# Latent attention: half of the key projections moved from before the score loop into it, with projection tiles renumbered to match

A Trainium2 kernel in raw Bass, reviewed for correctness before it was run.

## The reference

~~~python
import jax, jax.numpy as jnp
from jax import lax
import numpy as np
D_MODEL = 1024
BATCH = 1
SEQ = 512
DEPTH = 2
CHUNK = 64
SUB = 8
EPS = 1e-6
D_FF = 4 * D_MODEL
HALF_MIX = D_MODEL // 2
HG_DK = 128
HG_HEADS = HALF_MIX // 128
HG_DV = HALF_MIX // HG_HEADS
HG_KD = HG_HEADS * HG_DK
HG_VD = HG_HEADS * HG_DV
GLA_HEADS = HALF_MIX // 128
GLA_DV = HALF_MIX // GLA_HEADS
GLA_DK = GLA_DV // 2
GLA_KD = GLA_HEADS * GLA_DK
GLA_VD = GLA_HEADS * GLA_DV
GLA_GATE_RANK = 16
GLA_GATE_TEMP = 16.0
EVEN_SPLITS = (HG_KD, HG_KD, HG_VD, HG_VD, GLA_KD, GLA_KD, GLA_VD, GLA_VD, GLA_GATE_RANK)
EVEN_IN = 2 * HG_KD + 2 * HG_VD + 2 * GLA_KD + 2 * GLA_VD + GLA_GATE_RANK
EVEN_MIX = HG_VD + GLA_VD
MLA_HEADS = D_MODEL // 128
MLA_Q_RANK = 3 * D_MODEL // 8
MLA_KV_RANK = D_MODEL // 4
MLA_NOPE = 128
MLA_ROPE = 64
MLA_V = 128
ODD_SPLITS = (MLA_Q_RANK, MLA_KV_RANK, MLA_ROPE)
ODD_IN = MLA_Q_RANK + MLA_KV_RANK + MLA_ROPE
ROPE_THETA = 10000.0
Q_BLOCK = 128
MAX_POS_OFFSET = 8192
N_EVEN = (DEPTH + 1) // 2
N_ODD = DEPTH // 2
kernel_name = 'hybrid_hgrn2_gla_mla_trunk'
def split_cols(a, sizes):
    parts, start = [], 0
    for size in sizes:
        parts.append(a[..., start:start + size])
        start += size
    return parts
def rmsnorm(x, g):
    xf = x.astype(jnp.float32)
    y = xf * lax.rsqrt(jnp.mean(xf * xf, axis=-1, keepdims=True) + EPS)
    return (y * g.astype(jnp.float32)).astype(x.dtype)
def chunk_gated_linear_attention(q, k, v, log_g):
    B, T, H, DK = q.shape
    DV = v.shape[-1]
    NC, NS = T // CHUNK, CHUNK // SUB
    out_dtype = v.dtype
    f32 = jnp.float32
    def blocks(a):
        return a.astype(f32).reshape(B, NC, NS, SUB, H, a.shape[-1]).transpose(0, 4, 1, 2, 3, 5)
    q, k, v, lg = blocks(q), blocks(k), blocks(v), blocks(log_g)
    b = jnp.cumsum(lg.reshape(B, H, NC, CHUNK, DK), axis=3).reshape(B, H, NC, NS, SUB, DK)
    r = b[..., -1, :]
    tri = jnp.tril(jnp.ones((SUB, SUB), dtype=bool))[:, :, None]
    dd = b[..., :, None, :] - b[..., None, :, :]
    decay_diag = jnp.exp(jnp.where(tri, dd, -jnp.inf))
    a_diag = jnp.einsum('bhcitsd,bhcisd->bhcits', q[..., :, None, :] * decay_diag, k)
    qo = q[..., None, :] * jnp.exp(jnp.minimum(b[..., None, :] - r[:, :, :, None, None, :, :], 0.0))
    ko = k * jnp.exp(r[..., None, :] - b)
    before = (jnp.arange(NS)[None, :] < jnp.arange(NS)[:, None]).astype(f32)
    a_off = jnp.einsum('bhcitjd,bhcjsd->bhcitjs', qo, ko) * before[:, None, :, None]
    eye = jnp.eye(NS, dtype=f32)[:, None, :, None]
    a_full = (a_off + a_diag[..., :, :, None, :] * eye).reshape(B, H, NC, CHUNK, CHUNK)
    qc, kc, vc, bc = (a.reshape(B, H, NC, CHUNK, a.shape[-1]) for a in (q, k, v, b))
    o_intra = jnp.einsum('bhcts,bhcsv->bhctv', a_full, vc)
    last = bc[..., -1, :]
    kv = jnp.einsum('bhcsd,bhcsv->bhcdv', kc * jnp.exp(last[..., None, :] - bc), vc)
    def carry_state(state, inp):
        decay, kv_c = inp
        return decay[..., None] * state + kv_c, state
    _, s_prev = lax.scan(carry_state, jnp.zeros((B, H, DK, DV), f32),
                         (jnp.moveaxis(jnp.exp(last), 2, 0), jnp.moveaxis(kv, 2, 0)))
    s_prev = jnp.moveaxis(s_prev, 0, 2)
    o_inter = jnp.einsum('bhctd,bhcdv->bhctv', qc * jnp.exp(bc), s_prev)
    o = (o_intra + o_inter).transpose(0, 2, 3, 1, 4).reshape(B, T, H, DV)
    return o.astype(out_dtype)
def hgrn2_gla_mixer(h, w_in, lb, w_gate, b_gate, hg_norm, gla_norm, w_out):
    B, T, _ = h.shape
    f32 = jnp.float32
    hq, hf, hi, hg, gq, gk, gv, gr, ga = split_cols(h @ w_in, EVEN_SPLITS)
    def heads(a, n):
        return a.reshape(B, T, n, -1)
    forget = lb + (1.0 - lb) * jax.nn.sigmoid(hf.astype(f32))
    o_a = chunk_gated_linear_attention(heads(hq, HG_HEADS), heads(1.0 - forget, HG_HEADS),
                                       heads(hi, HG_HEADS), heads(jnp.log(forget), HG_HEADS))
    o_a = rmsnorm(o_a, hg_norm).reshape(B, T, HG_VD) * jax.nn.silu(hg)
    log_alpha = jax.nn.log_sigmoid((ga @ w_gate + b_gate).astype(f32)) / GLA_GATE_TEMP
    o_b = chunk_gated_linear_attention(heads(gq * GLA_DK ** -0.5, GLA_HEADS), heads(gk, GLA_HEADS),
                                       heads(gv, GLA_HEADS), heads(log_alpha, GLA_HEADS))
    o_b = rmsnorm(o_b, gla_norm).reshape(B, T, GLA_VD) * jax.nn.silu(gr)
    return jnp.concatenate([o_a, o_b], axis=-1) @ w_out
def rope(x, cos, sin):
    half = x.shape[-1] // 2
    x1 = x[..., :half].astype(jnp.float32)
    x2 = x[..., half:].astype(jnp.float32)
    return jnp.concatenate([x1 * cos - x2 * sin, x2 * cos + x1 * sin], axis=-1).astype(x.dtype)
def chunk_causal_attention(q_nope, q_rope, k_nope, k_rope, v):
    B, T, H, _ = q_nope.shape
    NB = T // Q_BLOCK
    scale = (MLA_NOPE + MLA_ROPE) ** -0.5
    key_chunk = jnp.arange(T) // CHUNK
    def one_block(inp):
        qn, qr, blk = inp
        s = (jnp.einsum('bqhd,bkhd->bhqk', qn, k_nope)
             + jnp.einsum('bqhd,bkd->bhqk', qr, k_rope)).astype(jnp.float32) * scale
        q_chunk = (blk * Q_BLOCK + jnp.arange(Q_BLOCK)) // CHUNK
        s = jnp.where(key_chunk[None, :] <= q_chunk[:, None], s, -jnp.inf)
        p = jax.nn.softmax(s, axis=-1).astype(v.dtype)
        return jnp.einsum('bhqk,bkhv->bqhv', p, v)
    def qblocks(a):
        return a.reshape(B, NB, Q_BLOCK, H, a.shape[-1]).transpose(1, 0, 2, 3, 4)
    out = lax.map(one_block, (qblocks(q_nope), qblocks(q_rope), jnp.arange(NB)))
    return out.transpose(1, 0, 2, 3, 4).reshape(B, T, H * MLA_V)
def mla_mixer(h, positions, w_in, q_norm, w_uq, kv_norm, w_ukv, w_out):
    B, T, _ = h.shape
    c_q, c_kv, k_rope = split_cols(h @ w_in, ODD_SPLITS)
    q = (rmsnorm(c_q, q_norm) @ w_uq).reshape(B, T, MLA_HEADS, MLA_NOPE + MLA_ROPE)
    kv = (rmsnorm(c_kv, kv_norm) @ w_ukv).reshape(B, T, MLA_HEADS, MLA_NOPE + MLA_V)
    q_nope, q_rope = q[..., :MLA_NOPE], q[..., MLA_NOPE:]
    k_nope, v = kv[..., :MLA_NOPE], kv[..., MLA_NOPE:]
    inv_freq = ROPE_THETA ** (-jnp.arange(0, MLA_ROPE, 2, dtype=jnp.float32) / MLA_ROPE)
    ang = positions.astype(jnp.float32)[..., None] * inv_freq
    cos, sin = jnp.cos(ang), jnp.sin(ang)
    q_rope = rope(q_rope, cos[:, :, None, :], sin[:, :, None, :])
    k_rope = rope(k_rope, cos, sin)
    return chunk_causal_attention(q_nope, q_rope, k_nope, k_rope, v) @ w_out
def sq_relu_mlp(h, w1, w2):
    return jnp.square(jax.nn.relu(h @ w1)) @ w2
def setup_inputs(seed: int = 0) -> dict:
    key = jax.random.key(seed)
    ks = jax.random.split(key, 18)
    f32 = jnp.float32
    def dense(k, shape):
        return jax.random.normal(k, shape, f32) * shape[-2] ** -0.5
    def gain(k, shape):
        return 1.0 + 0.02 * jax.random.normal(k, shape, f32)
    x = jax.random.normal(ks[0], (BATCH, SEQ, D_MODEL), f32)
    offset = jax.random.randint(ks[1], (BATCH, 1), 0, MAX_POS_OFFSET, dtype=jnp.int32)
    positions = offset + jnp.arange(SEQ, dtype=jnp.int32)[None, :]
    return {
        'x': x,
        'positions': positions,
        'norm_gains': gain(ks[2], (DEPTH, 4, D_MODEL)),
        'ev_w_in': dense(ks[3], (N_EVEN, D_MODEL, EVEN_IN)),
        'hg_lb_table': 0.5 * jax.random.normal(ks[4], (N_EVEN + 1, HG_KD), f32),
        'gla_w_gate': dense(ks[5], (N_EVEN, GLA_GATE_RANK, GLA_KD)),
        'gla_b_gate': 0.1 * jax.random.normal(ks[6], (N_EVEN, GLA_KD), f32),
        'hg_out_norm': gain(ks[7], (N_EVEN, HG_DV)),
        'gla_out_norm': gain(ks[8], (N_EVEN, GLA_DV)),
        'ev_w_out': dense(ks[9], (N_EVEN, EVEN_MIX, D_MODEL)),
        'od_w_in': dense(ks[10], (N_ODD, D_MODEL, ODD_IN)),
        'mla_q_norm': gain(ks[11], (N_ODD, MLA_Q_RANK)),
        'mla_w_uq': dense(ks[12], (N_ODD, MLA_Q_RANK, MLA_HEADS * (MLA_NOPE + MLA_ROPE))),
        'mla_kv_norm': gain(ks[13], (N_ODD, MLA_KV_RANK)),
        'mla_w_ukv': dense(ks[14], (N_ODD, MLA_KV_RANK, MLA_HEADS * (MLA_NOPE + MLA_V))),
        'od_w_out': dense(ks[15], (N_ODD, MLA_HEADS * MLA_V, D_MODEL)),
        'mlp_w1': dense(ks[16], (DEPTH, D_MODEL, D_FF)),
        'mlp_w2': dense(ks[17], (DEPTH, D_FF, D_MODEL)),
    }
def reference(x, positions, norm_gains, ev_w_in, hg_lb_table, gla_w_gate, gla_b_gate,
              hg_out_norm, gla_out_norm, ev_w_out, od_w_in, mla_q_norm, mla_w_uq,
              mla_kv_norm, mla_w_ukv, od_w_out, mlp_w1, mlp_w2):
    lb_all = jnp.cumsum(jax.nn.softmax(hg_lb_table.astype(jnp.float32), axis=0), axis=0)[:N_EVEN]
    for l in range(DEPTH):
        h = rmsnorm(x, norm_gains[l, 0])
        if l % 2 == 0:
            e = l // 2
            m = hgrn2_gla_mixer(h, ev_w_in[e], lb_all[e], gla_w_gate[e], gla_b_gate[e],
                                hg_out_norm[e], gla_out_norm[e], ev_w_out[e])
        else:
            o = l // 2
            m = mla_mixer(h, positions, od_w_in[o], mla_q_norm[o], mla_w_uq[o],
                          mla_kv_norm[o], mla_w_ukv[o], od_w_out[o])
        x = x + rmsnorm(m, norm_gains[l, 1])
        h = rmsnorm(x, norm_gains[l, 2])
        x = x + rmsnorm(sq_relu_mlp(h, mlp_w1[l], mlp_w2[l]), norm_gains[l, 3])
    return x
_drawn_inputs = setup_inputs
def setup_inputs(seed=0):
    import zlib
    import numpy as np
    out = dict(_drawn_inputs(seed))
    spreads = {}
    factors = {'hg_out_norm': 5.228, 'gla_out_norm': 5.345, 'mla_q_norm': 8.0, 'mla_kv_norm': 4.675}
    for name, (base, spread) in spreads.items():
        noise = np.random.default_rng([zlib.crc32(name.encode()), seed]).standard_normal(out[name].shape)
        drawn = base * np.exp(spread * noise) if base else spread * noise
        out[name] = __import__('jax').numpy.asarray(drawn.astype(out[name].dtype))
    for name, factor in factors.items():
        out[name] = (out[name] * factor).astype(out[name].dtype)
    return out
~~~

## The kernel before

This version passed the check below.

Parts that the change does not touch are left out, as marked.

~~~python
from contextlib import ExitStack
import concourse.bass as bass
from concourse import mybir
ALU = mybir.AluOpType
ACT = mybir.ActivationFunctionType
F32 = mybir.dt.float32
F32R = mybir.dt.float32r
I32 = mybir.dt.int32
AX_X = mybir.AxisListType.X
P = 128
T = 512
D = 1024
KD = D // P
NT = T // P
F = 4 * D
GROUPS = F // D
EPS = 1e-6
EXP_MAX = -87.0
HEADS = 4
GLA_DK = 64
GATE_RANK = 16
GATE_TEMP = 16.0
LEVELS = 7
PAIRS = 7
STEPS = [(0, 1), (2, 3), (4, 5), (6,)]
Q_RANK_T, KV_RANK_T = 3, 2
MLA_HEADS = 8
NOPE, ROPE, VDIM = 128, 64, 128
SCALE = float(NOPE + ROPE) ** -0.5
MASKED = -1e30
ODD = 704
HQ, HF, HI, HG, GQ, GK, GV, GR, GA = 0, 512, 1024, 1536, 2048, 2304, 2560, 3072, 3584
V_LB, V_BG, V_HGN, V_GLN, V_QN, V_KVN, V_ROWS = 64, 72, 74, 75, 76, 79, 81
STAGE, SPLIT = 2, 4
PHASES = 4
UNIT = KD * P
TWO_PI_A, TWO_PI_B, TWO_PI_C = 6.28125, 0.0019350051879882812, 3.0199159819567e-07
MAGIC = 12582912.0
PI_IN = 3.1415925
def trunk(nc, x, positions, norm_gains, ev_w_in, hg_lb_table, gla_w_gate, gla_b_gate, hg_out_norm,
          gla_out_norm, ev_w_out, od_w_in, mla_q_norm, mla_w_uq, mla_kv_norm, mla_w_ukv, od_w_out,
          mlp_w1, mlp_w2, rope_const, out):
    PACKS = [("gla", 0), ("gla", 1), ("hg", 0), ("hg", 1), ("hg", 2), ("hg", 3)]
    HEAD = [4, 5, 6, 7, 0, 1, 2, 3]
    PACK_OF = [0, 0, 1, 1, 2, 3, 4, 5]
    FIRST = [0, 2, 4, 5, 6, 7]
# ... lines 47 to 62 left out
    GATES = [(), (), (0,), (1,), (2, 3), (), (4, 5, 6), (7,)]
    SLOTS = []
    late = []
    for st in range(8):
# ... lines 67 to 74 left out
        if st == 7:
            todo += [(None, None)] * 2
        long_ = [i for i, (tile, col) in enumerate(todo) if col is not None or tile is None]
        n = len(long_)
        shares = [late] + [groups[a * len(groups) // n:(a + 1) * len(groups) // n] for a in range(n)]
        late = shares.pop()
        its_at = [[] for _ in todo]
        for a in range(1, n):
            i = long_[a]
            while i + 1 < len(todo) and todo[i + 1][1] is None and (todo[i + 1][0] or "z")[0] == "w":
                i += 1
            its_at[i] = items[(a - 1) * len(items) // (n - 1):a * len(items) // (n - 1)]
        for i, (tile, col) in enumerate(todo):
            a = long_.index(i) if i in long_ else None
            its = its_at[i]
            SLOTS.append((tile, col, its, [] if a is None else shares[a],
                          st if i == len(todo) - 1 and st < 6 else None))
    SLOTS += [(None, None, [], late, None)] + [(None, None, [], [], None)] * 5
    OUTPUTS, SQUARES, SUMS, MIXES = [[[] for _ in SLOTS] for _ in range(4)]
    pending = [[] for _ in range(4)]
    for i, (tile, col, _, groups, _) in enumerate(SLOTS):
        if col is not None or tile is None:
            OUTPUTS[i] = pending.pop(0)
            pending.append([])
# ... lines 99 to 106 left out
    for o in range(8):
        gap = min(square_slot[o + 1] - square_slot[o], 3)
        gate = [i for i, slot_ in enumerate(SLOTS) if slot_[0] == ("g", o)][0]
        MIXES[max(square_slot[o] + gap, gate)].append(o)
        SUMS[square_slot[o] + gap - 1].append(o)
    def rows(w, c0, c1):
# ... lines 113 to 118 left out
    ring = {"base": 0, "ext": 0}
    def add_tile(name, unit=None):
        tile_no[name] = len(tile_no)
        if unit is not None:
# ... lines 123 to 132 left out
    w = ev_w_in[0]
    add_tile(("ga", 0), add_unit(("ga", 0), [((KD, GATE_RANK), 0, GATE_RANK, rows(w, GA, GA + GATE_RANK))]))
    for tile, col, *_ in SLOTS:
        if tile is not None:
            add_tile(tile, None if col is None else add_unit(tile, [((KD, P), 0, P, rows(w, col, col + P))]))
    def add_out(name, w, pairs_):
        w = w.rearrange("(k p) c -> p k c", p=P)
# ... lines 140 to 143 left out
        for i in (0, 1):
            add_tile((name, 0, i))
        for t in range(NT):
            add_tile((name, 1, t))
    add_out("eo", ev_w_out[0], [2, 3, 0, 1])
    def add_mlp(layer):
        for g in range(GROUPS):
            for m in range(2 * KD):
                gains = [gain_col(layer, 2, 2 * (m % 4)), gain_col(layer, 2, 2 * (m % 4) + 1)] if m < KD else None
                add_unit(("mlp", layer, g, m), None, gains, "ext" if m // 4 % 2 else "base")
                add_tile(("mlp", layer, g, m))
    add_mlp(0)
    w = od_w_in[0].rearrange("(k p) c -> p k c", p=P)
    QC, KVC, RC = Q_RANK_T * P, KV_RANK_T * P, ROPE
    SIDE = P + ROPE
# ... lines 159 to 161 left out
                 [gain_col(1, 0, 2 * kp), gain_col(1, 0, 2 * kp + 1)])
    for kq in range(2):
        k = slice(4 * kq, 4 * kq + 4)
        add_unit(("ob", kq), [((4, SIDE), 0, P, w[:, k, 2 * P:3 * P]), ((4, SIDE), P, SIDE, w[:, k, QC + KVC:ODD])],
                 [gain_col(1, 0, 4 * kq + j) for j in range(4)], "ext")
    for t in range(NT):
        add_tile(("oa", t))
    for t in range(NT):
        add_tile(("ob", t))
    w = mla_w_ukv[0].rearrange("(k p) (h c) -> k p h c", p=P, c=NOPE + VDIM)
    RH = ROPE // 2
    def add_kv(what, c0):
        for g in range(2):
            u = add_unit((what, g), [((KV_RANK_T, 4 * P), None, k, w_kv[k, :, 4 * g:4 * g + 4, c0:c0 + P])
                                     for k in range(KV_RANK_T)], [V_KVN, V_KVN + 1])
            for j in range(4):
                add_tile((what, g, j), u)
    def add_q(a):
        c = 2 * a * (NOPE + ROPE)
        u = add_unit(("qr", a), [((Q_RANK_T, P), hh * ROPE, (hh + 1) * ROPE,
                                  rows(w_q, c + hh * 192 + NOPE, c + (hh + 1) * 192)) for hh in range(2)], q_gains)
        add_tile(("qr", a), u)
        u = add_unit(("qn", a), [((Q_RANK_T, 2 * P), hh * P, (hh + 1) * P, rows(w_q, c + hh * 192, c + hh * 192 + NOPE))
                                 for hh in range(2)], q_gains)
        add_tile(("qn", a, 0), u)
        add_tile(("qn", a, 1), u)
    w_kv, w_q = w, mla_w_uq[0]
    q_gains = [V_QN + k for k in range(Q_RANK_T)]
    add_kv("mv", NOPE)
    add_q(0)
    add_kv("mk", 0)
    for a in range(1, MLA_HEADS // 2):
        add_q(a)
    add_out("oo", od_w_out[0], range(4))
    add_mlp(1)
    n_units = len(units)
    loaded = []
    for u, (loads, _) in enumerate(units):
        loaded.append((loaded[u - STAGE] if u >= STAGE else 0) + 16 * (1 if loads is None else len(loads)))
    def unit_size(u):
        loads = units[u][0]
        return UNIT if loads is None else loads[0][0][0] * loads[0][0][1]
    with ExitStack() as ctx:
        def sb(name, shape, dt=F32, scope=ctx):
            return scope.enter_context(nc.sbuf_tensor(name, shape, dt))
        def sem(name):
            return ctx.enter_context(nc.semaphore(name))
        xr = sb("xr", [P, KD, T])
        h_hi = sb("h_hi", [P, KD, T], F32R)
# ... lines 211 to 248 left out
        with ExitStack() as s3:
# ... lines 250 to 259 left out
            mask_k = sb("mask_k", [P, P], F32R, s3)
            stat = sb("stat", [P, 4, 4 * MLA_HEADS], F32, s3)
        with ExitStack() as s4:
            wx = sb("wx", [P, SPLIT, 2, UNIT], F32R, s4)
# ... lines 264 to 271 left out
        GATE_SLOTS = 6
# ... lines 273 to 281 left out
        def key(h):
            if h < MLA_HEADS - 2:
                return a_hi[:, KV_RANK_T + h, :], a_lo[:, KV_RANK_T + h, :]
            if h == MLA_HEADS - 2:
                return h_hi[:, KD - 1, :], h_lo[:, KD - 1, :]
            return k_last[:, 0, :], k_last[:, 1, :]
# ... lines 288 to 290 left out
        ROPE_ROWS = [slice(0, ROPE), slice(ROPE, 2 * ROPE)]
        C_KV, C_Q, C_KR = 0, KV_RANK_T * P, (KV_RANK_T + Q_RANK_T) * P
        bank = [ctx.enter_context(nc.psum_tensor(f"bank{b}", [P, T], F32)) for b in range(2)]
        pp = [ctx.enter_context(nc.psum_tensor(f"pp{b}", [P, 8, P], F32)) for b in range(2)]
        po = ctx.enter_context(nc.psum_tensor("po", [P, T], F32))
        misc = ctx.enter_context(nc.psum_tensor("misc", [P, T], F32))
# ... lines 297 to 320 left out
        x_new = [sem(f"x_new{j}") for j in range(PHASES + 1)]
        turned, x_high, x_split = [[None if j == PHASES - 1 else sem(f"{what}{j}") for j in range(PHASES + 1)]
                                   for what in ("turned", "x_high", "x_split")]
        START = PHASES
        first_done = {j: sem(f"first_done{j}") for j in (0, 2)}
# ... lines 326 to 420 left out
        AHEAD, IDLE_SLOT = 5, 38
        EO, OO = unit_no[("eo", 0, 2)], unit_no[("oo", 0, 0)]
        LAST_EARLY = EO + SPLIT
        MLP = [(tile_no[("mlp", l, 0, 0)], unit_no[("mlp", l, 0, 0)], 1 + 2 * l) for l in range(2)]
# ... lines 425 to 501 left out
        def _(pool):
# ... lines 503 to 511 left out
            for lv in range(2, LEVELS):
                L = 64 >> lv
# ... lines 514 to 521 left out
            for p in range(len(PACKS)):
                pool.wait_ge(b_ready, p + 1)
                for lv in range(LEVELS + 1):
# ... lines 525 to 527 left out
                    L = 64 >> lv
                    if lv < LEVELS:
                        ref = halves(b_sb[:, :], L)[:, :, 0, L - 1:L]
                    else:
                        L = P // 2
# ... lines 533 to 581 left out
        def _(act):
# ... lines 583 to 586 left out
            def first_norm():
# ... lines 588 to 605 left out
                split_high(act, 3)
            def pump(u):
                v = u + SPLIT
                split_high(act, v, free=tile_of_unit[u])
# ... lines 610 to 662 left out
            def sigmoid(t, clamped, ready):
# ... lines 664 to 666 left out
                nc.scalar.activation(t, t, ACT.Exp, scale=-1.0).then_inc(ready, 1)
            def evacuate(what, i):
                n = tile_no[(what, i)]
                ps = bank[n % 2][:, :]
# ... lines 671 to 756 left out
            def mlp(layer):
# ... lines 758 to 761 left out
                def group(i, last):
                    for m in range(2 * KD):
                        n, u = n0 + m, u0 + m + AHEAD
                        wait_tile(act, n, i)
                        late = last and m + AHEAD >= 2 * KD
                        if m < KD:
                            if m >= 2:
# ... lines 769 to 776 left out
                        if not late:
                            split_high(act, u, i)
                        elif layer == 0 and m < 2 * KD - 1:
                            split_high(act, next_u + m + AHEAD - 2 * KD)
                        if m < KD:
                            act.wait_ge(hid_f32[layer], m + 1 + KD * i)
                            nc.scalar.copy(a_hi[:, m, :], tmp[:, m % 2, :]).then_inc(hid_high[layer], 1)
                        elif last and m >= KD + NT and layer == 0:
                            token_high(j, m - KD - NT)
                            if m == 2 * KD - 1:
# ... lines 787 to 810 left out
            QW = 1.0 / (Q_RANK_T * P * SCALE ** 2)
            for t in range(NT):
# ... lines 813 to 823 left out
                if t >= 2:
                    kv_hi(t - 2)
            split_high(act, unit_no[("mv", 0)])
            for t in range(NT):
                n, c = tile_no[("ob", t)], slice(t, t + 1)
# ... lines 829 to 844 left out
                if t < 3:
                    split_high(act, unit_no[("mv", 0)] + t + 1)
            for g in range(2):
                for j in range(4):
                    n = tile_no[("mv", g, j)]
                    wait_tile(act, n)
                    nc.scalar.activation(v_tok[:, j, g * T:(g + 1) * T], bank[n % 2][:, :], ACT.Copy).then_inc(vt_ready, 1)
                    if g == 0 and j < 2:
                        q_hi(2 + j)
                pump(unit_no[("mv", g)])
            def query_high(h):
                n = tile_no[("qn", h // 2, h % 2)]
                wait_tile(act, n)
                nc.scalar.activation(query(h)[0], bank[n % 2][:, :], ACT.Copy).then_inc(qn_high, 1)
            def key_high(h):
                n = tile_no[("mk", h // 4, h % 4)]
                wait_tile(act, n)
                nc.scalar.activation(key(h)[0], bank[n % 2][:, :], ACT.Copy).then_inc(kt_high, 1)
            def rope_high(a):
                act.wait_ge(qr_sum, a + 1)
                for hh in range(2):
                    r = ROPE_ROWS[hh]
                    nc.scalar.copy(q_rope[r, a % 2, hh, :], q_sum_f32[r, :]).then_inc(qr_high, 1)
            def att_out(h):
                act.wait_ge(pv_done, h + 1)
                nc.scalar.copy(a_hi[:, h, :], po[:, :]).then_inc(att_high, 1)
            pump(unit_no[("qr", 0)])
            query_high(0)
            query_high(1)
            pump(unit_no[("qn", 0)])
            for h in range(MLA_HEADS):
                key_high(h)
                if h == 4:
                    rope_high(0)
                if h == 5:
                    pump(unit_no[("mk", 0)])
            pump(unit_no[("mk", 1)])
            for j in range(4 * MLA_HEADS + 2):
                if j < 4 * MLA_HEADS:
                    width = (j % 4 + 1) * P
                    act.wait_ge(nmax_ready, j + 1)
                    nc.scalar.activation(prob[:, j % 3, 0:width], s_bank[j % 3][:, 0:width], ACT.Exp,
                                         bias=stat[:, 3, j:j + 1], scale=r_q[:, j % 4:j % 4 + 1],
                                         accum_out=stat[:, 1, j:j + 1]).then_inc(prob_exp, 1)
                if j >= 2:
                    i = j - 2
                    h, qb = divmod(i, 4)
                    act.wait_ge(pt_done, i + 1)
                    if qb == 0 and h >= 2:
                        act.wait_ge(pv_done, h - 1)
                    nc.scalar.copy(turned_probs(h)[:, 0:qb + 1, qb * P:(qb + 1) * P],
                                   t_bank[i % 2][:, 0:qb + 1, :]).then_inc(pt_ready, 1)
                a, step = j // 8 + 1, j % 8
                if a < MLA_HEADS // 2:
                    if step == 1:
                        pump(unit_no[("qr", a)])
                    elif step == 4:
                        query_high(2 * a)
                    elif step == 5:
                        rope_high(a)
                    elif step == 6:
                        query_high(2 * a + 1)
                        pump(unit_no[("qn", a)])
                if j >= 7 and j % 4 == 3:
                    att_out(j // 4 - 1)
            att_out(MLA_HEADS - 1)
            split_high(act, OO + SPLIT)
            linear_out("oo", 2, OO, MLP[1][1])
            mlp(1)
        @block.vector
        def _(dve):
            ch = Chain(dve, dve_chain)
            def pump(u):
                split_low(dve, u + SPLIT)
            def token_low(j, t):
                for q in range(2):
                    dve.wait_ge(x_high[j], 2 * t + q + 1)
                    nc.vector.tensor_tensor(h_lo[:, 4 * q:4 * q + 4, tokens(t)], turn_bank(t, q),
# ... lines 923 to 949 left out
            t0, t1 = vec[:, V_LB:V_LB + HEADS], vec[:, V_LB + HEADS:V_LB + 2 * HEADS]
            ch.link(nc.vector.tensor_tensor(lbt[:, 0, :], t0, t1, ALU.max))
            ch.link(nc.vector.tensor_tensor(lbt[:, 1, :], t0, lbt[:, 0, :], ALU.subtract))
            nc.vector.tensor_tensor(lbt[:, 2, :], t1, lbt[:, 0, :], ALU.subtract).then_inc(vec_ready, 1)
# ... lines 954 to 962 left out
            def decayed(p, lv):
                item = p * (LEVELS + 2) + lv
                q, k, e, x_ = qs[p % 3], ks[p % 3], dec[:, item % 3, :], xls[p % 2]
                done = p * (2 * LEVELS + 3) + 2 * lv
                if lv == 0 and p >= 2:
                    dve.wait_ge(p_done, PAIRS * FIRST[p - 1])
                dve.wait_ge(e_ready, done + 2 if lv <= LEVELS else done + 1)
                if lv < LEVELS:
                    L = 64 >> lv
# ... lines 972 to 979 left out
                else:
                    if p >= 2:
                        dve.wait_ge(o_done, FIRST[p - 1])
                    nc.vector.tensor_tensor(qes[p % 2], q, e, ALU.mult).then_inc(xl_ready, 1)
            def clamp(what, i):
                n = tile_no[(what, i)]
                wait_tile(dve, n)
                if what == "f":
                    dve.wait_ge(b_ready, i)
                    nc.vector.tensor_scalar(t_f[:, :], bank[n % 2][:, :], EXP_MAX, None, ALU.max).then_inc(f_clamped, 1)
                else:
                    dve.wait_ge(f_gate, 2)
                    if i >= 1:
                        dve.wait_ge(gate_ready, i)
                    nc.vector.tensor_scalar(t_g[:, :], bank[n % 2][:, :], EXP_MAX, None, ALU.max).then_inc(g_clamped, 1)
            def evacuate(what, i):
                n = tile_no[(what, i)]
                if what == "f":
                    a = PACKS[i][1]
                    dve.wait_ge(f_sig, i - 1)
                    ch.link(nc.vector.tensor_scalar(t_f[:, :], t_f[:, :], lbt[:, 5, a:a + 1], lbt[:, 4, a:a + 1],
                                                    ALU.mult, ALU.add))
                    nc.vector.tensor_scalar(ks[i % 3], t_f[:, :], -1.0, 1.0, ALU.mult, ALU.add).then_inc(f_gate, 1)
                elif what == "g":
                    dve.wait_ge(g_sig, i + 1)
                    if i >= GATE_SLOTS:
                        dve.wait_ge(mix_f32, i - GATE_SLOTS + 1)
                    nc.vector.tensor_tensor(y[:, i % GATE_SLOTS, :], bank[n % 2][:, :], t_g[:, :],
                                            ALU.mult).then_inc(gate_ready, 1)
                elif what == "z":
                    dve.wait_ge(f_log, i + 1)
                    nc.vector.scalar_tensor_tensor(out=t_f[:, :], in0=t_f[:, :], scalar=0.0, in1=t_g[:, :],
# ... lines 1012 to 1063 left out
            for i, (tile, col, items, groups, end) in enumerate(SLOTS):
                if tile is not None:
                    if tile[0] in "fg":
                        clamp(*tile)
                    if col is not None:
                        wait_tile(dve, tile_no[tile])
                        split_low(dve, unit_no[tile] + SPLIT - 1)
                    evacuate(*tile)
# ... lines 1072 to 1112 left out
            def mlp(layer):
                n0, u0, j = MLP[layer]
                next_u = u0 + 16 * GROUPS
                def group(i, first, last):
                    for m in range(2 * KD):
                        n, u = n0 + m, u0 + m + AHEAD
                        late = last and m + AHEAD >= 2 * KD
                        q = m - KD
                        h, t = divmod(q, NT)
# ... lines 1122 to 1128 left out
                        else:
# ... lines 1130 to 1132 left out
                            else:
                                dve.wait_ge(y_ready[j], q + 1 + KD * (i - 1))
                                nc.vector.tensor_tensor(y[:, ys, :], y[:, ys, :], bank[n % 2][:, :],
                                                        ALU.add).then_inc(y_ready[j], 1)
                        if last and h == 1:
                            dve.wait_ge(y_ready[j], (GROUPS - 1) * KD + q + 1)
                            gained(j, t, h, y[:, ys, :], tmp[:, t % 2, :])
                            new_x(j, t, tmp[:, t % 2, :])
                        if not late:
                            split_low(dve, u, i)
                        elif layer == 0 and m < 2 * KD - 1:
                            split_low(dve, next_u + m + AHEAD - 2 * KD)
                        if m < KD:
                            dve.wait_ge(hid_high[layer], m + 1 + KD * i)
                            nc.vector.tensor_tensor(a_lo[:, m, :], tmp[:, m % 2, :], a_hi[:, m, :].bitcast(F32),
                                                    ALU.subtract).then_inc(hid_ready[layer], 1)
                        elif last and h == 0:
                            if t == 0:
                                dve.wait_ge(gbc_in, 16 * (j + 1))
                            dve.wait_ge(y_squared[j], t + 1)
                            gained(j, t, h, y[:, ys, :], y[:, ys, :])
                        elif last and layer == 0:
                            token_low(j, t)
                group(0, True, False)
# ... lines 1157 to 1174 left out
            kv_lo(1)
            split_low(dve, unit_no[("mv", 0)])
            kv_lo(2)
            split_low(dve, unit_no[("mv", 0)] + 1)
            kv_lo(3)
            split_low(dve, unit_no[("mv", 0)] + 2)
            q_lo(0)
            split_low(dve, unit_no[("mv", 0)] + 3)
            for t in range(1, NT):
                q_lo(t)
# ... lines 1185 to 1191 left out
            nc.vector.tensor_tensor(kr[:, 1, :], q_sum_f32[:, :], kr[:, 0, :].bitcast(F32),
                                    ALU.subtract).then_inc(rope_ready, 1)
            def key_low(h):
                hi, lo = key(h)
                dve.wait_ge(kt_high, h + 1)
                nc.vector.tensor_tensor(lo, bank[tile_no[("mk", h // 4, h % 4)] % 2][:, :], hi.bitcast(F32),
                                        ALU.subtract).then_inc(kt_ready, 1)
            def query_low(h):
                hi, lo = query(h)
                dve.wait_ge(qn_high, h + 1)
                nc.vector.tensor_tensor(lo, bank[tile_no[("qn", h // 2, h % 2)] % 2][:, :], hi.bitcast(F32),
                                        ALU.subtract).then_inc(qn_ready, 1)
            def rotate(a):
                n = tile_no[("qr", a)]
                wait_tile(dve, n)
                if a >= 1:
# ... lines 1208 to 1213 left out
            def rotated(a):
                dve.wait_ge(rot_halves, 64 * (a + 1))
                dve.wait_ge(rot_read, 2 * a + 1)
                nc.vector.tensor_tensor(q_sum_f32[:, :], q_sum_f32[:, :], rot, ALU.subtract).then_inc(qr_sum, 1)
            def rope_low(a):
                for hh in range(2):
                    dve.wait_ge(qr_high, 2 * a + hh + 1)
                    r, other = ROPE_ROWS[hh], ROPE_ROWS[1 - hh]
                    nc.vector.tensor_tensor(q_rope[other, a % 2, hh, :], q_sum_f32[r, :],
                                            q_rope[r, a % 2, hh, :].bitcast(F32), ALU.subtract).then_inc(qr_ready, 1)
            def att_out(h):
                dve.wait_ge(att_high, h + 1)
                nc.vector.tensor_tensor(a_lo[:, h, :], po[:, :], a_hi[:, h, :].bitcast(F32),
                                        ALU.subtract).then_inc(att_ready, 1)
            for g in range(2):
                pump(unit_no[("mv", g)])
            dve.wait_ge(rope_ready, 1)
            dve.wait_ge(rq_ready, NT)
            rotate(0)
            pump(unit_no[("qr", 0)])
            query_low(0)
            query_low(1)
            pump(unit_no[("qn", 0)])
            for h in range(MLA_HEADS):
                key_low(h)
                if h == 3:
                    rotated(0)
                if h == 5:
                    pump(unit_no[("mk", 0)])
                    rope_low(0)
            pump(unit_no[("mk", 1)])
            for j in range(4 * MLA_HEADS + 2):
                if j < 4 * MLA_HEADS:
                    width = (j % 4 + 1) * P
                    dve.wait_ge(s_done, j + 1)
                    ch.link(nc.vector.tensor_reduce(stat[:, 0, j:j + 1], s_bank[j % 3][:, 0:width], AX_X, ALU.max,
                                                    negate=True))
                    nc.vector.tensor_scalar(stat[:, 3, j:j + 1], stat[:, 0, j:j + 1], r_q[:, j % 4:j % 4 + 1], None,
                                            ALU.mult).then_inc(nmax_ready, 1)
                if 1 <= j <= 4 * MLA_HEADS:
                    i = j - 1
                    width = (i % 4 + 1) * P
                    dve.wait_ge(prob_exp, i + 1)
                    ch.link(nc.vector.reciprocal(stat[:, 2, i:i + 1], stat[:, 1, i:i + 1]))
                    nc.vector.tensor_scalar(prob[:, i % 3, 0:width], prob[:, i % 3, 0:width], stat[:, 2, i:i + 1], None,
                                            ALU.mult).then_inc(prob_ready, 1)
                a, step = j // 8 + 1, j % 8
                if a < MLA_HEADS // 2:
                    if step == 1:
                        rotate(a)
                    elif step == 2:
                        pump(unit_no[("qr", a)])
                    elif step == 4:
                        rotated(a)
                    elif step == 5:
                        query_low(2 * a)
                    elif step == 6:
                        rope_low(a)
                    elif step == 7:
                        query_low(2 * a + 1)
                        pump(unit_no[("qn", a)])
                if j >= 8 and j % 4 == 0:
                    att_out(j // 4 - 2)
            att_out(MLA_HEADS - 1)
            split_low(dve, OO + SPLIT)
            linear_out("oo", 2, OO, MLP[1][1])
            mlp(1)
        @block.tensor
        def _(pe):
            def mm3(dst, wh, wl, xh, xl_, first, last):
                nc.tensor.matmul(dst, wh, xl_, start=first, stop=False)
                nc.tensor.matmul(dst, wl, xh, start=False, stop=False)
                return nc.tensor.matmul(dst, wh, xh, start=False, stop=last)
            def slot(u, cols):
                n = unit_size(u)
                hi, lo = w_slot(u)
# ... lines 1290 to 1332 left out
            def out_head(name, j, t, idx, order):
# ... lines 1334 to 1339 left out
                else:
                    dst = flat[t - 2]
                    if idx == 0:
                        pe.wait_ge(a_ready, 8 * PAIRS) if j == 0 else pe.wait_ge(prob_exp, 4 * MLA_HEADS)
                if t == 0 or idx == KD - 1:
                    pe.wait_ge(mix_ready if j == 0 else att_ready, idx + 1)
# ... lines 1346 to 1353 left out
            EO_ORDER, OO_ORDER = HEAD, list(range(KD))
            FILL = {38: [(0, 0), (0, 1)], 39: [(0, 2), (0, 3)], 40: [(0, 4), (1, 0)], 41: [(1, 1), (1, 2), (1, 3)],
                    42: [(1, 4)], 43: [(0, 5), (1, 5), (0, 6), (1, 6)]}
            def project(tile, col):
                n = tile_no[tile]
                what, i = tile
                if what == "z":
                    pe.wait_ge(ga_ready, 1)
                    wait_bank(pe, n)
                    nc.tensor.matmul(bank[n % 2][:, :], w_gate[:, i * P:(i + 1) * P], ga_t[:, :], start=True,
                                     stop=True).then_inc(tile_done, 1)
                    return
                if what == "w":
                    pe.wait_ge(v_raw, i + 1)
                    wait_bank(pe, n)
# ... lines 1369 to 1372 left out
                    return
                feature_tile(unit_no[tile], n, h_hi, h_lo)
            def head_rows(o):
                w_ = P if HEAD[o] < 4 else GLA_DK
                first = (o - FIRST[PACK_OF[o]]) * w_
                return slice(first, first + w_)
            def pairs(lead, step):
# ... lines 1380 to 1383 left out
                for plane in STEPS[step]:
# ... lines 1385 to 1389 left out
                    for c in range(NT):
                        s = slice(c * P, (c + 1) * P)
                        dst = {o: planes[plane_no(o, plane) % 4][:, c, :] for o, _ in heads}
                        if plane == 0:
                            for lv in range(2):
                                L = 64 >> lv
                                for b in range(0, P, 2 * L):
                                    for o, r in heads:
                                        left = xls[p % 2][r, lv, c * P + b:c * P + b + L]
                                        right = xls[p % 2][r, lv, c * P + b + L:c * P + b + 2 * L]
                                        ins = nc.tensor.matmul(dst[o][b:b + L, b + L:b + 2 * L], left, right, start=True,
                                                               stop=True)
                                        if c == NT - 1 and lv == 1 and b == P // 2:
                                            ins.then_inc(p_done, 1)
                        else:
# ... lines 1405 to 1485 left out
            TURN_AT = 5
            def mlp(layer):
                n0, u0, j = MLP[layer]
                def up(n, u, m, c, first_use, i):
                    lo_at = 0 if i is None else 16 * (i - 1)
                    for k in range(KD):
# ... lines 1492 to 1495 left out
                        d = slice(m % 4 * P, (m % 4 + 1) * P)
                        if c.stop == T and c.start and m == 0:
                            pe.wait_ge(x_split[j - 1], 7 + k // 4)
                        elif c.start == 0 and c.stop < T and m == 0:
                            pe.wait_ge(x_split[j - 1], 5 + k // 4)
                        ins = mm3(bank[n % 2][:, c], wh[:, k % 2, d], wl[:, k % 2, d], h_hi[:, k, c], h_lo[:, k, c],
                                  k == 0, k == KD - 1)
                    return ins
                def group(g, i=None):
# ... lines 1505 to 1516 left out
                    for q in range(KD):
                        h, t = divmod(q, NT)
                        wait_bank(pe, n + KD + q, i)
                        for k in range(KD):
# ... lines 1521 to 1528 left out
                            if k == KD - 1:
                                ins.then_inc(tile_done, 1)
                            if k == TURN_AT and g == GROUPS - 1 and h == 1 and t >= 1 and layer == 0:
                                turn_tokens(j, t - 1)
                group(0)
# ... lines 1534 to 1594 left out
            for g in range(2):
                u = unit_no[("mv", g)]
                wh, wl = slot(u, T)
                pe.wait_ge(lo_ready, u + 1)
                for t in range(NT):
                    n = tile_no[("mv", g, t)]
                    wait_bank(pe, n)
                    pe.wait_ge(kv_split, t + 1)
                    for k in range(KV_RANK_T):
                        ins = mm3(bank[n % 2][:, :], a_hi[:, k, tokens(t)], a_lo[:, k, tokens(t)], wh[:, k, :], wl[:, k, :],
                                  k == 0, k == KV_RANK_T - 1)
                    ins.then_inc(tile_done, 1)
                    if g == 0 and t < 2:
                        turn_q(2 + t)
            def project_qr(a):
                feature_tile(unit_no[("qr", a)], tile_no[("qr", a)], h_hi, h_lo, kt=Q_RANK_T)
            def project_qn(h):
                a, hh = divmod(h, 2)
                feature_tile(unit_no[("qn", a)], tile_no[("qn", a, hh)], h_hi, h_lo, kt=Q_RANK_T, cols=2 * P, c0=hh * P)
            pe.wait_ge(q_split, NT)
            project_qr(0)
            project_qn(0)
            project_qn(1)
            for h in range(MLA_HEADS):
                g, j = divmod(h, 4)
                feature_tile(unit_no[("mk", g)], tile_no[("mk", g, j)], a_hi, a_lo, kt=KV_RANK_T, cols=T, c0=j * P)
            def scores(j):
                h, qb = divmod(j, 4)
                a, hh = divmod(h, 2)
                s = slice(qb * P, (qb + 1) * P)
                width = (qb + 1) * P
                dst = s_bank[j % 3]
                if j >= 3:
                    pe.wait_ge(prob_exp, j - 2)
                if qb == 0:
                    pe.wait_ge(qr_ready, 2 * a + hh + 1)
                    pe.wait_ge(qn_ready, h + 1)
                if j == 0:
                    pe.wait_ge(kt_ready, MLA_HEADS)
                q_hi, q_lo = query(h)
                k_hi, k_lo = key(h)
                for part in range(2):
                    nc.tensor.matmul(dst[:, 0:width], q_rope[:, a % 2, hh, s], kr[:, part, 0:width], start=part == 0,
                                     stop=False)
                mm3(dst[:, 0:width], q_hi[:, s], q_lo[:, s], k_hi[:, 0:width], k_lo[:, 0:width], False, False)
                nc.tensor.matmul(dst[:, width - P:width], mask_q[:, :], mask_k[:, :], start=False,
                                 stop=True).then_inc(s_done, 1)
            def transposes(j):
                pe.wait_ge(prob_ready, j + 1)
                if j >= 2:
                    pe.wait_ge(pt_ready, j - 1)
                for kb in range(j % 4 + 1):
                    ins = nc.tensor.transpose(t_bank[j % 2][:, kb, :], prob[:, j % 3, kb * P:(kb + 1) * P], ident[:, :])
                ins.then_inc(pt_done, 1)
            def values(h):
                pe.wait_ge(pt_ready, 4 * h + 4)
                if h >= 1:
                    pe.wait_ge(att_ready, h)
                for kb in range(NT):
                    ins = nc.tensor.matmul(po[:, kb * P:T], v_tok[:, kb, h * P:(h + 1) * P],
                                           turned_probs(h)[:, kb, kb * P:T],
                                           start=(kb == 0), stop=(kb == NT - 1))
                ins.then_inc(pv_done, 1)
            pe.wait_ge(consts_ready, 6)
            pe.wait_ge(rope_ready, 1)
            for j in range(4 * MLA_HEADS + 2):
                if j < 4 * MLA_HEADS:
                    scores(j)
                a, step = j // 8 + 1, j % 8
                if a < MLA_HEADS // 2:
                    if step == 0:
                        project_qr(a)
                    elif step in (3, 5):
                        project_qn(2 * a + step // 4)
                if 2 <= j:
                    transposes(j - 2)
                if j >= 6 and j % 4 == 2:
                    values(j // 4 - 1)
            def oo_first():
                for o in range(KD - 1):
                    out_head("oo", 2, 0, o, OO_ORDER)
                values(MLA_HEADS - 1)
                for t in (1, 2, 3):
                    for o in range(KD - 1):
                        out_head("oo", 2, t, o, OO_ORDER)
            linear_out("oo", 2, OO_ORDER, oo_first)
            mlp(1)
_INS = ["x", "positions", "norm_gains", "ev_w_in", "hg_lb_table", "gla_w_gate", "gla_b_gate", "hg_out_norm",
        "gla_out_norm", "ev_w_out", "od_w_in", "mla_q_norm", "mla_w_uq", "mla_kv_norm", "mla_w_ukv", "od_w_out",
        "mlp_w1", "mlp_w2"]
def kernel(**inputs):
# ... lines 1686 to 1690 left out
    rope_const = np.stack([np.tile(inv_freq, 4), np.tile(sign, 2)], axis=1).astype(np.float32)
# ... lines 1692 to 1694 left out
    args = [nc.dram_tensor(n, a.shape, mybir.dt.from_np(a.dtype), kind="ExternalInput").ap() for n, a in arrays.items()]
    out = nc.dram_tensor("out_0", (1, T, D), F32, kind="ExternalOutput").ap()
# ... lines 1697 to 1700 left out
~~~

## The change

Only the keys of heads 0 to 3 are projected before attention starts. The keys of heads 4 to 7 are interleaved with the first score blocks, so the tensor engine reaches the softmax pipeline sooner. `SIDE_TILES` gives the block at which each side projection is issued and also fixes the tile numbering. `KEY_HIGH` and `KEY_LOW` place the matching evacuations on the scalar and vector engines. The weight pumps for `mk`, `qr` and `qn` move to points after the last tile that uses each unit.

~~~diff
--- before.py
+++ after.py
@@ -173,26 +173,35 @@
     def add_kv(what, c0):
         for g in range(2):
             u = add_unit((what, g), [((KV_RANK_T, 4 * P), None, k, w_kv[k, :, 4 * g:4 * g + 4, c0:c0 + P])
                                      for k in range(KV_RANK_T)], [V_KVN, V_KVN + 1])
-            for j in range(4):
-                add_tile((what, g, j), u)
+            if what == "mv":
+                for j in range(4):
+                    add_tile((what, g, j), u)
     def add_q(a):
         c = 2 * a * (NOPE + ROPE)
         u = add_unit(("qr", a), [((Q_RANK_T, P), hh * ROPE, (hh + 1) * ROPE,
                                   rows(w_q, c + hh * 192 + NOPE, c + (hh + 1) * 192)) for hh in range(2)], q_gains)
-        add_tile(("qr", a), u)
         u = add_unit(("qn", a), [((Q_RANK_T, 2 * P), hh * P, (hh + 1) * P, rows(w_q, c + hh * 192, c + hh * 192 + NOPE))
                                  for hh in range(2)], q_gains)
-        add_tile(("qn", a, 0), u)
-        add_tile(("qn", a, 1), u)
     w_kv, w_q = w, mla_w_uq[0]
     q_gains = [V_QN + k for k in range(Q_RANK_T)]
     add_kv("mv", NOPE)
     add_q(0)
     add_kv("mk", 0)
     for a in range(1, MLA_HEADS // 2):
         add_q(a)
+    FIRST_KEYS = 4
+    SIDE_TILES = {}
+    for a in range(1, MLA_HEADS // 2):
+        for step, tile in ((0, ("qr", a)), (3, ("qn", a, 0)), (5, ("qn", a, 1))):
+            SIDE_TILES[8 * (a - 1) + step] = tile
+    for step, h in ((1, 4), (2, 5), (4, 6), (7, 7)):
+        SIDE_TILES[step] = ("mk", h // 4, h % 4)
+    for tile in [("qr", 0), ("qn", 0, 0), ("qn", 0, 1)] + [("mk", 0, h) for h in range(FIRST_KEYS)]:
+        add_tile(tile, unit_no[tile[:2]])
+    for step in sorted(SIDE_TILES):
+        add_tile(SIDE_TILES[step], unit_no[SIDE_TILES[step][:2]])
     add_out("oo", od_w_out[0], range(4))
     add_mlp(1)
     n_units = len(units)
     loaded = []
@@ -867,19 +876,17 @@
                     nc.scalar.copy(q_rope[r, a % 2, hh, :], q_sum_f32[r, :]).then_inc(qr_high, 1)
             def att_out(h):
                 act.wait_ge(pv_done, h + 1)
                 nc.scalar.copy(a_hi[:, h, :], po[:, :]).then_inc(att_high, 1)
+            KEY_HIGH = {2: 4, 3: 5, 5: 6, 8: 7}
             pump(unit_no[("qr", 0)])
             query_high(0)
             query_high(1)
             pump(unit_no[("qn", 0)])
-            for h in range(MLA_HEADS):
+            for h in range(FIRST_KEYS):
                 key_high(h)
-                if h == 4:
-                    rope_high(0)
-                if h == 5:
-                    pump(unit_no[("mk", 0)])
-            pump(unit_no[("mk", 1)])
+            rope_high(0)
+            pump(unit_no[("mk", 0)])
             for j in range(4 * MLA_HEADS + 2):
                 if j < 4 * MLA_HEADS:
                     width = (j % 4 + 1) * P
                     act.wait_ge(nmax_ready, j + 1)
@@ -894,18 +901,25 @@
                         act.wait_ge(pv_done, h - 1)
                     nc.scalar.copy(turned_probs(h)[:, 0:qb + 1, qb * P:(qb + 1) * P],
                                    t_bank[i % 2][:, 0:qb + 1, :]).then_inc(pt_ready, 1)
                 a, step = j // 8 + 1, j % 8
+                if j in KEY_HIGH:
+                    key_high(KEY_HIGH[j])
                 if a < MLA_HEADS // 2:
-                    if step == 1:
+                    if step == 1 and a > 1:
                         pump(unit_no[("qr", a)])
                     elif step == 4:
                         query_high(2 * a)
                     elif step == 5:
                         rope_high(a)
                     elif step == 6:
                         query_high(2 * a + 1)
-                        pump(unit_no[("qn", a)])
+                        if a > 1:
+                            pump(unit_no[("qn", a)])
+                if j == 8:
+                    pump(unit_no[("mk", 1)])
+                    pump(unit_no[("qr", 1)])
+                    pump(unit_no[("qn", 1)])
                 if j >= 7 and j % 4 == 3:
                     att_out(j // 4 - 1)
             att_out(MLA_HEADS - 1)
             split_high(act, OO + SPLIT)
@@ -1233,16 +1247,15 @@
             pump(unit_no[("qr", 0)])
             query_low(0)
             query_low(1)
             pump(unit_no[("qn", 0)])
-            for h in range(MLA_HEADS):
+            KEY_LOW = {3: 4, 5: 5, 7: 6, 9: 7}
+            for h in range(FIRST_KEYS):
                 key_low(h)
-                if h == 3:
+                if h == 1:
                     rotated(0)
-                if h == 5:
-                    pump(unit_no[("mk", 0)])
-                    rope_low(0)
-            pump(unit_no[("mk", 1)])
+            pump(unit_no[("mk", 0)])
+            rope_low(0)
             for j in range(4 * MLA_HEADS + 2):
                 if j < 4 * MLA_HEADS:
                     width = (j % 4 + 1) * P
                     dve.wait_ge(s_done, j + 1)
@@ -1257,12 +1270,18 @@
                     ch.link(nc.vector.reciprocal(stat[:, 2, i:i + 1], stat[:, 1, i:i + 1]))
                     nc.vector.tensor_scalar(prob[:, i % 3, 0:width], prob[:, i % 3, 0:width], stat[:, 2, i:i + 1], None,
                                             ALU.mult).then_inc(prob_ready, 1)
                 a, step = j // 8 + 1, j % 8
+                if j in KEY_LOW:
+                    key_low(KEY_LOW[j])
+                if j == 9:
+                    pump(unit_no[("mk", 1)])
+                    pump(unit_no[("qr", 1)])
+                    pump(unit_no[("qn", 1)])
                 if a < MLA_HEADS // 2:
                     if step == 1:
                         rotate(a)
-                    elif step == 2:
+                    elif step == 2 and a > 1:
                         pump(unit_no[("qr", a)])
                     elif step == 4:
                         rotated(a)
                     elif step == 5:
@@ -1270,9 +1289,10 @@
                     elif step == 6:
                         rope_low(a)
                     elif step == 7:
                         query_low(2 * a + 1)
-                        pump(unit_no[("qn", a)])
+                        if a > 1:
+                            pump(unit_no[("qn", a)])
                 if j >= 8 and j % 4 == 0:
                     att_out(j // 4 - 2)
             att_out(MLA_HEADS - 1)
             split_low(dve, OO + SPLIT)
@@ -1614,11 +1634,13 @@
             pe.wait_ge(q_split, NT)
             project_qr(0)
             project_qn(0)
             project_qn(1)
-            for h in range(MLA_HEADS):
+            def project_k(h):
                 g, j = divmod(h, 4)
                 feature_tile(unit_no[("mk", g)], tile_no[("mk", g, j)], a_hi, a_lo, kt=KV_RANK_T, cols=T, c0=j * P)
+            for h in range(FIRST_KEYS):
+                project_k(h)
             def scores(j):
                 h, qb = divmod(j, 4)
                 a, hh = divmod(h, 2)
                 s = slice(qb * P, (qb + 1) * P)
@@ -1628,10 +1650,10 @@
                     pe.wait_ge(prob_exp, j - 2)
                 if qb == 0:
                     pe.wait_ge(qr_ready, 2 * a + hh + 1)
                     pe.wait_ge(qn_ready, h + 1)
-                if j == 0:
-                    pe.wait_ge(kt_ready, MLA_HEADS)
+                if qb == 0:
+                    pe.wait_ge(kt_ready, max(h + 1, FIRST_KEYS))
                 q_hi, q_lo = query(h)
                 k_hi, k_lo = key(h)
                 for part in range(2):
                     nc.tensor.matmul(dst[:, 0:width], q_rope[:, a % 2, hh, s], kr[:, part, 0:width], start=part == 0,
@@ -1659,14 +1681,16 @@
             pe.wait_ge(rope_ready, 1)
             for j in range(4 * MLA_HEADS + 2):
                 if j < 4 * MLA_HEADS:
                     scores(j)
-                a, step = j // 8 + 1, j % 8
-                if a < MLA_HEADS // 2:
-                    if step == 0:
+                if j in SIDE_TILES:
+                    what, a, *hh = SIDE_TILES[j]
+                    if what == "qr":
                         project_qr(a)
-                    elif step in (3, 5):
-                        project_qn(2 * a + step // 4)
+                    elif what == "qn":
+                        project_qn(2 * a + hh[0])
+                    else:
+                        project_k(4 * a + hh[0])
                 if 2 <= j:
                     transposes(j - 2)
                 if j >= 6 and j % 4 == 2:
                     values(j // 4 - 1)
~~~

## The check

The check is the build for the chip, then a run in the instruction-level simulator with its race detector on. The run must end, and the outputs must be finite and agree with the reference within bounds. The ways it can end:

A. it passes
B. a data race: two accesses to the same memory (SBUF, PSUM or DRAM) that nothing orders, a PSUM bank conflict among them
C. a semaphore race: a wait that different increments can meet, or an increment or clear that is not ordered with a wait and can change what the wait sees
D. deadlock or hang: instructions wait on each other for ever, whether the build finds the cycle, the simulator stops, or the run times out
E. NaN or inf turns up in an output or on the way
F. wrong values: finite, but they differ from the reference by more than the check allows
G. a read of memory that was never written or still holds another tile's data, or an access out of bounds
H. the build refuses the kernel: no space, an operand or instruction that the hardware rules do not allow, or a check of the builder such as low-precision accumulation
I. the chip stops the program with an error

## The review, before the run

**Tile order.** After `mk 0,3`, the tiles are numbered by sorted step: 0 `qr1`, 1 `mk1,0`, 2 `mk1,1`, 3 `qn1,0`, 4 `mk1,2`, 5 `qn1,1`, 7 `mk1,3`, 8 `qr2`, then 11, 13, 16, 19, 21. The steps do not collide, and PE issues in the same order, so `tile_done` counts match `wait_tile`. `unit_no[tile[:2]]` resolves for all three tile kinds.

**PSUM `bank[n % 2]`.** This is the risk. There are only two banks, so tile n may start only after tile n-2 has been read. The body of `wait_bank` is not shown. For `mk` tiles the last reader is `key_low`, which increments `kt_ready`. The old eight back-to-back key tiles could only be safe by waiting on that. The side tiles from j=1 to j=11 against the reader of n-2:
- `mk1,0` (PE j=1) needs `key_low(3)`, before the loop: fine.
- `mk1,1` (PE j=2) needs `rotate(1)`, DVE j=1: fine.
- `qn1,0` (PE j=3) needs `key_low(4)`, DVE j=3. That trip needs `s_done` 4, and `scores(3)` is issued before the side tile: fine.
- `mk1,2` (PE j=4) needs `key_low(5)`. `KEY_LOW = {3: 4, 5: 5, 7: 6, 9: 7}` puts it at DVE j=5.
- `qn1,1` (PE j=5) needs `query_low(2)`, DVE j=5: same trip, fine.
- `mk1,3` (PE j=7) needs `key_low(6)`, DVE j=7: fine.
- `qr2` (PE j=8) needs `query_low(3)`, DVE j=7: fine.
- `qn2,0` (PE j=11) needs `key_low(7)`, DVE j=9: fine.

The `mk1,2` row does not close:
- DVE trip 5 opens with `dve.wait_ge(s_done, j + 1)`, so it waits for 6.
- PE has issued `scores(0)` to `scores(4)` when it reaches the side tile of j=4, so `s_done` is 5.
- `scores(5)` comes after `project_k(6)` in PE program order.
- `project_k(6)` waits for `kt_ready` to reach 6, and only `key_low(5)` supplies that.
- ACT cannot break the cycle. `key_high(5)` at ACT j=3 only raises `kt_high`, and DVE has not reached the code that reads it.

PE and DVE therefore wait on each other. If `wait_bank` did not wait for that read, the same place would be a PSUM race instead. Calling `key_low(5)` in DVE trip 4 would close it, since `kt_high` reaches 6 in ACT trip 3.

**Nothing seen to fail earlier.**
- Before the loop, `rotated(0)` still precedes `rope_high(0)` and `rope_low(0)`.
- `scores(0)` needs `kt_ready` 4, which four `key_low` calls give.
- `transposes(0)` and `transposes(1)` get `prob_ready` from DVE trips 1 and 2.

**Latent `a_hi[:, 0:2]` against `att_out`.** `project_k(7)` at PE j=7 still reads rows 0 and 1, and ACT's `att_out(0)` writes row 0 in its trip 7. Before that, ACT waits for `pt_done` 6, from `transposes(5)`, which PE issues after `project_k(7)`. The Trainium skill's TensorE page says matmuls start and end in program order, so this is safe. The DVE write of `a_lo` follows through `att_high`.

**Key storage.** Keys 4 and 5 are `a_hi` rows 6 and 7, key 6 is `h_hi` row 7, and key 7 is `k_last`. Attention outputs reach rows 6 and 7 long after the scores of those heads. Safe.

**Weight slots.** `pump(mk0)` before the loop splits `qr2`, needed at PE j=8. `pump(mk1)` at ACT j=8 and DVE j=9 splits `qn2`, needed at PE j=11. `qr1` and `qn1` follow in unit order, and the `a > 1` guards avoid double pumping. Safe.

**Score waits.** `max(h + 1, FIRST_KEYS)` at `qb == 0` covers each head's key. Totals stay at eight `kt_high` and eight `kt_ready`. Numerics are unchanged.

The place deserving least trust is `mk1,2` at PE step 4 against `KEY_LOW[5]`.

Chances: A 3%, B 3%, C 1%, D 90%, E 0.5%, F 1%, G 0.5%, H 1%, I 0%.

Forecast: D

## The result

The version deadlocked.

~~~text
DeadlockException: Deadlock detected!
simulate(): machine quiescent with 42 timeline(s) still parked — deadlock:
  core 0 I-2053: parked on SemWait { wait: SyncWait { sync_type: semaphore, id: 215, ant_name: Some("pt_done"), wait_mode: sem_ge_imm, wait_value: Some(3), wait_reg: None }, receive_overhead_ns: 8 }
  core 0 I-2055: parked on DeviceAcquire { device: Engine { engine: Activation, component: WAIT_STAGE }, role: OTHER, parts: DeviceParts { mask: 65535, mode: 0 } }
  core 0 I-2057: parked on DeviceAcquire { device: Engine { engine: Activation, component: WAIT_STAGE }, role: OTHER, parts: DeviceParts { mask: 65535, mode: 0 } }
  core 0 I-2059: parked on DeviceAcquire { device: Engine { engine: Activation, component: WAIT_STAGE }, role: OTHER, parts: DeviceParts { mask: 65535, mode: 0 } }
  core 0 I-2061: parked on DeviceAcquire { device: Engine { engine: Activation, component: WAIT_STAGE }, role: OTHER, parts: DeviceParts { mask: 65535, mode: 0 } }
  core 0 I-2063: parked on DeviceAcquire { device: Engine { engine: Activation, component: WAIT_STAGE }, role: OTHER, parts: DeviceParts { mask: 65535, mode: 0 } }
  core 0 I-2064: parked on DeviceAcquire { device: Engine { engine: Activation, component: WAIT_STAGE }, role: OTHER, parts: DeviceParts { mask: 65535, mode: 0 } }
  core 0 I-2066: parked on DeviceAcquire { device: Engine { engine: Activation, component: WAIT_STAGE }, role: OTHER, parts: DeviceParts { mask: 65535, mode: 0 } }
  core 0 I-2068: parked on DeviceAcquire { device: Engine { engine: Activation, component: WAIT_STAGE }, role: OTHER, parts: DeviceParts { mask: 65535, mode: 0 } }
  core 0 I-2072: parked on DeviceAcquire { device: Engine { engine: Activation, component: ISSUE_QUEUE }, role: OTHER, parts: DeviceParts { mask: 65535, mode: 0 } }
  core 0 I-2072: parked on DeviceAcquire { device: Engine { engine: Activation, component: SEQ }, role: OTHER, parts: DeviceParts { mask: 65535, mode: 0 } }
  core 0 I-3976: parked on SemWait { wait: SyncWait { sync_type: semaphore, id: 211, ant_name: Some("s_done"), wait_mode: sem_ge_imm, wait_value: Some(6), wait_reg: None }, receive_overhead_ns: 7 }
  core 0 I-3978: parked on DeviceAcquire { device: Engine { engine: DVE, component: WAIT_STAGE }, role: OTHER, parts: DeviceParts { mask: 65535, mode: 0 } }
  core 0 I-3980: parked on DeviceAcquire { device: Engine { engine: DVE, component: WAIT_STAGE }, role: OTHER, parts: DeviceParts { mask: 65535, mode: 0 } }
  core 0 I-3982: parked on DeviceAcquire { device: Engine { engine: DVE, component: WAIT_STAGE }, role: OTHER, parts: DeviceParts { mask: 65535, mode: 0 } }
[cut]
~~~

## The repair

A later version passed the same check. Against the failing version:

~~~diff
--- before.py
+++ after.py
@@ -1242,19 +1242,19 @@
             for g in range(2):
                 pump(unit_no[("mv", g)])
             dve.wait_ge(rope_ready, 1)
             dve.wait_ge(rq_ready, NT)
             rotate(0)
             pump(unit_no[("qr", 0)])
             query_low(0)
             query_low(1)
             pump(unit_no[("qn", 0)])
-            KEY_LOW = {3: 4, 5: 5, 7: 6, 9: 7}
+            KEY_LOW = {3: 4, 4: 5, 7: 6, 9: 7}
             for h in range(FIRST_KEYS):
                 key_low(h)
                 if h == 1:
                     rotated(0)
             pump(unit_no[("mk", 0)])
             rope_low(0)
             for j in range(4 * MLA_HEADS + 2):
                 if j < 4 * MLA_HEADS:
                     width = (j % 4 + 1) * P
~~~

## Why

The fault lies between two tables. `KEY_LOW = {3: 4, 5: 5, 7: 6, 9: 7}` runs `key_low(5)` on the vector engine in trip 5. The entry `(4, 6)` in `for step, h in ((1, 4), (2, 5), (4, 6), (7, 7)):` makes PE project key 6 in trip 4.

The projections share two PSUM banks through `bank[n % 2]`. In the new numbering the side tiles run `("qr", 1)`, key 4, key 5, `("qn", 1, 0)`, key 6. The tile two before key 6 is therefore key 5, in the same bank. Its last reader is `key_low(5)`, whose subtract increments `kt_ready`. Keys 0 to 4 come first, so that increment is the sixth.

**Code order**
- PE, trip 4: `scores(4)`, then `project_k(6)`, then `transposes(2)`.
- PE, trip 5: `scores(5)` comes first.
- DVE, trip 5: `dve.wait_ge(s_done, j + 1)`, a wait for 6, stands before the `if j in KEY_LOW:` block that runs `key_low(5)`.
- ACT, trip 4: `act.wait_ge(pt_done, i + 1)` with i = 2, a wait for 3.

**The cycle**
- Once `scores(4)` is done, `s_done` is 5. The sixth increment comes from `scores(5)`, which PE issues after `project_k(6)`.
- `project_k(6)` needs the bank that `key_low(5)` has yet to read.
- DVE cannot reach `key_low(5)` until `s_done` is 6.

ACT is a bystander. Its trip 3 already ran `key_high(5)`, so `kt_high` is not what is missing. It waits for the third `pt_done`, which comes from `transposes(2)`, behind `project_k(6)` in PE order.

The report fits. I-3976 is parked on `s_done` with `wait_value: Some(6)`. That is j + 1 = 6, so DVE is in trip 5 and has passed the wait for 5. I-2053 is parked on `pt_done` with `wait_value: Some(3)`. That is i = 2, so ACT is in trip 4.

PE therefore finished `scores(4)` but neither `transposes(2)` nor `scores(5)`. The two waits of `transposes(2)` itself are met. `prob_ready` 3 comes from DVE trip 3, and `pt_ready` 1 from ACT trip 2. What remains between is `project_k(6)`. Its weight unit had already served keys 4 and 5, which leaves the bank. The `WAIT_STAGE` and `ISSUE_QUEUE` entries for ACT, and the `WAIT_STAGE` entries for DVE, are instructions queued on those two engines.

**The repair** changes one entry, `5: 5` to `4: 5`. In trip 4 the opening wait of DVE is for `s_done` 5, which `scores(4)` gives before `project_k(6)`. It also waits for `prob_exp` 4 and `kt_high` 6, both from ACT trip 3. ACT passes that trip with `pt_done` 2, from `transposes(1)` in PE trip 3. No edge leads back to PE trip 4 after the side tile.

This is a cure. Every wait is kept, and the read that frees the bank now runs before the wait that depended on it. The repaired version passed with the race detector on. The other three entries of `KEY_LOW`, along with `KEY_HIGH` and the moved pumps, were left alone and are not part of the fault.

**Not settled.** The bodies of `wait_bank` and `feature_tile` are left out above, and no PE entry is among the printed lines of the report. That PE stands in the bank wait, and on which semaphore, is inferred from the neighbouring waits and from the one-entry repair.

## On a chip

A chip would hang here too: PE starts its matmuls and DVE its instructions in program order, so PE and DVE would wait on each other until the execute timed out. This rests on the code's order and on the Trainium skill's "Debugging Trainium Hangs", which lists unsatisfiable semaphore waits as a cause of kernel hangs; it was not run on a chip.

## The review in hindsight

The review was right, in letter and in cause. The deciding step was the table that set the listed side tiles against the DVE trip that reads the tile two before each. It then compared that trip's opening wait with what PE had issued by then. For seven of the eight tiles listed, the read lies in an earlier trip, or in the same trip behind a score block that PE issues first. `qn1,0`, `qn1,1` and `mk1,3` need a read in the same trip and still pass, because `scores(j)` precedes the side tile. `mk1,2` is the only one that needs a read from the following trip, and the review worked it out as `s_done` 5 against a wait for 6.

It inferred what the hidden `wait_bank` waits for from the old run of eight key tiles, and it covered the other possibility by naming a PSUM race. It also proposed the move to trip 4 that the repair made. It cleared ACT as a party to the cycle, but it did not foresee where ACT would park: on `pt_done` 3, behind the same PE tile.

## What to carry to other kernels

When a producer's work is moved into another engine's pipelined loop, list for each new tile the earlier tile in the same bank and the trip in which its last reader runs. Then compare the waits that open that reader's trip with what the producer has issued before the tile. With two banks and a loop that starts by waiting on the producer, a read in the producer's own trip can be early enough, while one trip later closes a cycle.
